# A change to a kernel

A Trainium2 kernel in Tile. Each change is traced through the code before it is run; then its result is given, and at the end why.

## The inputs

From the reference program:

~~~python
D_MODEL = 1024
BATCH = 1
SEQ = 256
DEPTH = 2
N_MIXERS = 3
D_HEAD = 64
ROT_DIM = D_HEAD // 4
ROPE_THETA = 500000.0
D_FF = 2816
PLE_DIM = 256
RMS_EPS = 1e-6
NEG_INF = -1e30
N_NORMS = 8
A_PAIRS = ((128, 1), (512, 4), (2048, 16))
A_HEADS = 8
A_BLOCK = 64
B_HEADS = 16
B_KV_HEADS = 4
B_RADIUS = 128
B_BLOCK = 128
C_HEADS = 16
GRID_W = 64
NA_ROWS = 8
NA_COLS = 16
NA_QC = 16
NA_KC = 2 * NA_QC
kernel_name = "hybrid_dilated_swa_natten_macaron"
_drawn_inputs = setup_inputs
def setup_inputs(seed: int = 0) -> dict:
    key = jax.random.key(seed)
    ks = jax.random.split(key, 16)
    f32 = jnp.float32
    def dense(k, shape, fan_in):
        return jax.random.normal(k, shape, f32) * (fan_in ** -0.5)
    n_a = len(range(0, DEPTH, N_MIXERS))
    n_b = len(range(1, DEPTH, N_MIXERS))
    n_c = len(range(2, DEPTH, N_MIXERS))
    ng = len(A_PAIRS)
    return {
        "x": jax.random.normal(ks[0], (BATCH, SEQ, D_MODEL), f32),
        "p": jax.random.normal(ks[1], (DEPTH, BATCH, SEQ, PLE_DIM), f32),
        "norm_g": 1.0 + 0.02 * jax.random.normal(ks[2], (DEPTH, N_NORMS, D_MODEL), f32),
        "ffn_wi": dense(ks[3], (DEPTH, 2, D_MODEL, 2 * D_FF), D_MODEL),
        "ffn_wo": dense(ks[4], (DEPTH, 2, D_FF, D_MODEL), D_FF),
        "ple_proj": dense(ks[5], (DEPTH, PLE_DIM, D_MODEL), PLE_DIM),
        "ple_gate": dense(ks[6], (DEPTH, D_MODEL, D_MODEL), D_MODEL),
        "a_wqkv": dense(ks[7], (n_a, D_MODEL, 3 * ng * A_HEADS * D_HEAD), D_MODEL),
        "a_wo": dense(ks[8], (n_a, A_HEADS * D_HEAD, D_MODEL), A_HEADS * D_HEAD),
        "b_wqkv": dense(ks[9], (n_b, D_MODEL, (B_HEADS + 2 * B_KV_HEADS) * D_HEAD), D_MODEL),
        "b_wo": dense(ks[10], (n_b, B_HEADS * D_HEAD, D_MODEL), B_HEADS * D_HEAD),
        "b_sink": 0.5 * jax.random.normal(ks[11], (n_b, B_HEADS), f32),
        "c_wqkv": dense(ks[12], (n_c, D_MODEL, 3 * C_HEADS * D_HEAD), D_MODEL),
        "c_wo": dense(ks[13], (n_c, C_HEADS * D_HEAD, D_MODEL), C_HEADS * D_HEAD),
        "c_rpb": 0.1 * jax.random.normal(ks[14], (n_c, C_HEADS, 2 * NA_ROWS - 1, 2 * NA_COLS - 1), f32),
    }
def setup_inputs(seed=0):
    import zlib
    import numpy as np
    out = dict(_drawn_inputs(seed))
    spreads = {}
    factors = {'b_sink': 8.0}
    for name, (base, spread) in spreads.items():
        noise = np.random.default_rng([zlib.crc32(name.encode()), seed]).standard_normal(out[name].shape)
        drawn = base * np.exp(spread * noise) if base else spread * noise
        out[name] = __import__('jax').numpy.asarray(drawn.astype(out[name].dtype))
    for name, factor in factors.items():
        out[name] = (out[name] * factor).astype(out[name].dtype)
    return out
~~~

## The kernel

This version passes the check below.

~~~python
from contextlib import ExitStack
import concourse.bass as bass
import concourse.tile as tile
from concourse import mybir
from concourse.masks import make_identity
from concourse._compat import with_exitstack
F32 = mybir.dt.float32
F32R = mybir.dt.float32r
I32 = mybir.dt.int32
AF = mybir.ActivationFunctionType
ALU = mybir.AluOpType
P = 128
D = 1024
KT = D // P
DFF = 2816
NJ = DFF // 256
DH = 64
EPS = 1e-6
PASSES = ((0, 0), (0, 1), (1, 0))
@with_exitstack
def trunk_kernel(ctx, tc, x, p, norm_g, ffn_wi, ffn_wo, ple_proj, ple_gate, a_wqkv, a_wo,
                 b_wqkv, b_wo, b_sink, rope, mask_a, mask_b, out):
    nc = tc.nc
    pool = lambda name, bufs, **kw: ctx.enter_context(tc.tile_pool(name=name, bufs=bufs, **kw))
    const = pool("const", 1)
    stat = pool("stat", 8)
    raws = pool("raws", 4)
    wts = pool("wts", 9)
    hgs = pool("hgs", 1)
    m4 = pool("m4", 11)
    w2 = pool("w2", 12)
    ps_y = pool("ps_y", 4, space=bass.MemoryType.PSUM)
    ps_a = pool("ps_a", 2, space=bass.MemoryType.PSUM)
    ps_t = pool("ps_t", 2, space=bass.MemoryType.PSUM)
    ident = const.tile([P, P], F32, name="ident")
    make_identity(nc, ident)
    h = [const.tile([P, D], F32, name=f"h{t}") for t in range(2)]
    def small():
        return stat.tile([P, 1], F32, name="small", tag="small", bufs=40)
    def w2_tile(shape, dt=F32):
        return w2.tile(shape, dt, name="w2t", tag="w2t")
    def m4_tile(shape, dt=F32):
        return m4.tile(shape, dt, name="m4t", tag="m4t")
    def bank(which, shape=(P, 512)):
        pl = {"y": ps_y, "a": ps_a, "t": ps_t}[which]
        return pl.tile(list(shape), F32, name=f"ps{which}", tag=f"ps{which}")
    def split(dst_hi, dst_lo, src):
        nc.scalar.copy(dst_hi, src)
        nc.vector.tensor_tensor(dst_lo, src, dst_hi.bitcast(F32), ALU.subtract)
    def weight(loads, later=False):
        raw = raws.tile([P, 1024], F32, name="raw", tag="raw")
        w = wts.tile([P, 2, 1024], F32R, name="w", tag="w")
        for dst, src in loads:
            nc.sync.dma_start(dst(raw), src)
        def halves():
            for i in range(0, 1024, 512):
                split(w[:, 0, i:i + 512], w[:, 1, i:i + 512], raw[:, i:i + 512])
            return w
        if later:
            return halves
        split(w[:, 0, :], w[:, 1, :], raw)
        return w
    def weight_kt2(src, c, cols, later=False):
        n = len(cols)
        wd = 512 // n
        v = src[c * 256:(c + 1) * 256, :].rearrange("(kt p) f -> p kt f", p=P)
        return weight([
            (lambda r, i=i: r.rearrange("p (kt f) -> p kt f", kt=2)[:, :, i * wd:(i + 1) * wd],
             v[:, :, c0:c0 + wd]) for i, c0 in enumerate(cols)], later)
    def weight_rows(src, k):
        return weight([(lambda r: r, src[k * P:(k + 1) * P, :])])
    def inv_rms(parts, factor):
        k = 256.0 / (3.0 * factor)
        accs = []
        for a in parts:
            junk = w2_tile([P, 512])
            s = small()
            nc.scalar.activation(junk, a, AF.Square, scale=k / 32.0, accum_out=s)
            accs.append(s)
        v, z0, t0, z1, t1, q, r = [small() for _ in range(7)]
        stt = nc.vector.scalar_tensor_tensor
        nc.vector.tensor_scalar(v, accs[0], accs[1], EPS * k * k, ALU.add, ALU.add)
        nc.vector.tensor_scalar(z0.bitcast(I32), v.bitcast(I32), -0.5, 1597463007.0 - 2.0 ** 31, ALU.mult, ALU.add)
        stt(t0, z0, z0, v, ALU.mult, ALU.mult)
        stt(z1, t0, -3.0, z0, ALU.add, ALU.mult)
        stt(t1, z1, z1, v, ALU.mult, ALU.mult)
        stt(q, t1, -40.0 / 3.0, t1, ALU.add, ALU.mult)
        stt(r, q, 80.0, z1, ALU.add, ALU.mult)
        return r
    def load_g(row):
        gb = const.tile([P, D], F32, name="gb", tag="gb", bufs=2)
        nc.sync.dma_start(gb, norm_g[row // 8, row % 8:row % 8 + 1, :].partition_broadcast(P))
        return gb
    class Act:
        def __init__(self, t, row):
            self.t, self.row, self.T = t, row, None
        def fin(self):
            if self.T is not None:
                return
            t = self.t
            self.T = hgs.tile([P, 2, D], F32R, name=f"hgT{t}", tag=f"hgT{t}")
            for q in range(2):
                pt = bank("t")
                for k in range(4):
                    kk = 4 * q + k
                    nc.tensor.transpose(pt[:, k * P:(k + 1) * P], h[t][:, kk * P:(kk + 1) * P], ident)
                hg = w2_tile([P, 4, P])
                nc.vector.tensor_tensor(hg, pt.rearrange("p (k q) -> p k q", k=4),
                                        gcol[:, 4 * q:4 * q + 4, self.row].unsqueeze(2).broadcast_to([P, 4, P]), ALU.mult)
                qs = slice(q * 512, (q + 1) * 512)
                split(self.T[:, 0, qs], self.T[:, 1, qs], hg.rearrange("p k q -> p (k q)"))
            self.rstd = inv_rms([h[t][:, 0:512], h[t][:, 512:1024]], 1.0)
    def boundary(t, y, gb, factor, row):
        yg = []
        for i in range(2):
            g = w2_tile([P, 512])
            nc.vector.tensor_tensor(g, y[i], gb[:, i * 512:(i + 1) * 512], ALU.mult)
            yg.append(g)
        r = inv_rms(y, factor)
        for i in range(2):
            s = slice(i * 512, (i + 1) * 512)
            nc.vector.scalar_tensor_tensor(h[t][:, s], yg[i], r, h[t][:, s], ALU.mult, ALU.add)
        if row is not None:
            return Act(t, row)
    def lhs(a, hl, k):
        return a.T[:, hl, k * P:(k + 1) * P]
    def nothing():
        pass
    def proj(ps, a, ws, mid=nothing, part=range(4)):
        a.fin()
        for c in part:
            for k in range(2):
                for n, (xh, wh) in enumerate(PASSES):
                    nc.tensor.matmul(ps, lhs(a, xh, 2 * c + k), ws[c][:, wh, k * 512:(k + 1) * 512],
                                     start=(c == 0 and k == 0 and n == 0), stop=(c == 3 and k == 1 and n == 2))
            if c == 1:
                mid()
    def rowprods(y, lhsf, ws, first=True, last=True, tail=2, after=None):
        n = len(ws)
        tail = min(tail, n) if last else 0
        def one(k, half):
            for i, (xh, wh) in enumerate(PASSES):
                nc.tensor.matmul(y[half], lhsf(k, xh), ws[k][:, wh, half * 512:(half + 1) * 512],
                                 start=(first and k == 0 and i == 0), stop=(last and k == n - 1 and i == 2))
        for k in range(n - tail):
            for half in range(2):
                one(k, half)
            if after:
                after(k)
        for half in range(2):
            for k in range(n - tail, n):
                one(k, half)
    def ffn(acts, wi, wo, gb, row, nxt, first=None):
        w1, w2s, sus, uT, y, fps = {}, {}, {}, {}, {}, {}
        if first:
            w1[0] = first
        def f1(t, j, mid=nothing, part=range(4)):
            if j not in w1:
                w1[j] = [weight_kt2(wi, c, (j * 256, DFF + j * 256)) for c in range(4)]
            if 0 in part:
                fps[t] = bank("a")
            ps = fps[t]
            proj(ps, acts[t], w1[j], mid, part)
            if 3 not in part:
                return
            su = w2_tile([P, 2, 256])
            nc.scalar.activation(su[:, 0, :], ps[:, 0:256], AF.Silu, scale=acts[t].rstd)
            nc.vector.scalar_tensor_tensor(su[:, 1, :], ps[:, 256:512], acts[t].rstd, su[:, 0, :],
                                           ALU.mult, ALU.mult)
            sus[t, j] = su
        def tr(t, j):
            su = sus.pop((t, j))
            pt = bank("t")
            for f in range(2):
                nc.tensor.transpose(pt[:, f * P:(f + 1) * P], su[:, 1, f * P:(f + 1) * P], ident)
            u = w2_tile([P, 2, 256], F32R)
            split(u[:, 0, :], u[:, 1, :], pt[:, 0:256])
            uT[t, j] = u
        def f2(t, j):
            if j not in w2s:
                w2s[j] = [weight_rows(wo, 2 * j + f) for f in range(2)]
            if j == 0:
                y[t] = [bank("y") for _ in range(2)]
            u = uT.pop((t, j))
            rowprods(y[t], lambda f, hl: u[:, hl, f * P:(f + 1) * P], w2s[j], j == 0, j == NJ - 1)
        f1(0, 0)
        f1(0, 1, acts[1].fin)
        tr(0, 0)
        f1(1, 0)
        tr(0, 1)
        f2(0, 0)
        f1(1, 1)
        tr(1, 0)
        f2(1, 0)
        for j in range(2, NJ - 1):
            f1(0, j)
            tr(1, j - 1)
            f1(1, j)
            tr(0, j)
            f2(0, j - 1)
            f2(1, j - 1)
        j = NJ - 1
        f1(0, j)
        tr(1, j - 1)
        f2(0, j - 1)
        tr(0, j)
        f1(1, j, part=(0, 1))
        f2(0, j)
        a0 = boundary(0, y[0], gb, 0.5, row)
        f1(1, j, part=(2, 3))
        f2(1, j - 1)
        nxt()
        tr(1, j)
        a0.fin()
        f2(1, j)
        a1 = boundary(1, y[1], gb, 0.5, row)
        return [a0, a1]
    rp = const.tile([P, 2, 32], F32, name="rp")
    def rope_(q, t, nh):
        v = q.rearrange("p (h d) -> p h d", d=DH)
        rt = w2_tile([P, 2, 8, 16])
        cc = rp[:, t, 0:16].unsqueeze(1).broadcast_to([P, nh, 16])
        sn = rp[:, t, 16:24].unsqueeze(1).broadcast_to([P, nh, 8])
        sp = rp[:, t, 24:32].unsqueeze(1).broadcast_to([P, nh, 8])
        a, b = rt[:, 0, 0:nh, :], rt[:, 1, 0:nh, :]
        nc.vector.tensor_tensor(b[:, :, 0:8], v[:, :, 8:16], sn, ALU.mult)
        nc.vector.tensor_tensor(b[:, :, 8:16], v[:, :, 0:8], sp, ALU.mult)
        nc.vector.tensor_tensor(a, v[:, :, 0:16], cc, ALU.mult)
        nc.vector.tensor_tensor(v[:, :, 0:16], a, b, ALU.add)
    def neg_scaled(a):
        r = small()
        nc.vector.tensor_scalar(r, a.rstd, -0.125, None, ALU.mult)
        return r
    def heads_T(src, dst, t, n):
        pt = bank("t")
        for i in range(n):
            nc.tensor.transpose(pt[:, i * P:(i + 1) * P], src[:, i * P:(i + 1) * P], ident)
        nc.scalar.copy(dst, pt[:, 0:n * P].rearrange("p (n q) -> p n q", n=n))
    def pv_out(o_ps, oT, slot):
        split(oT[:, 0, slot, :], oT[:, 1, slot, :], o_ps[:, 0:P])
    def transpose_p(sm_of, kts):
        pt = bank("t")
        for i, a in enumerate(kts):
            nc.tensor.transpose(pt[:, i * P:(i + 1) * P], sm_of(a), ident)
        pT = w2_tile([P, 4, P])
        nc.scalar.copy(pT, pt.rearrange("p (n q) -> p n q", n=4))
        return pT
    def out_proj(t, oTs, ws, y):
        rowprods(y, lambda k, hl: oTs[k // 4][:, hl, k % 4, :], ws)
    def mixer_a(acts, gb, row):
        msk = const.tile([P, 2, 512], F32, name="msk", tag="msk")
        nc.sync.dma_start(msk, mask_a.rearrange("(t p) k -> p t k", p=P))
        ns = {}
        def nscale(t):
            if t not in ns:
                ns[t] = neg_scaled(acts[t])
            return ns[t]
        V = {}
        qT, kT = {}, {}
        pend = []
        def flush():
            while pend:
                pend.pop()()
        def block(kind, g):
            ws = [weight_kt2(a_wqkv[0], c, ((kind * 3 + g) * 512,)) for c in range(4)]
            if kind == 2:
                dst = V[g] = m4_tile([P, 2, 512])
            else:
                dst = (qT, kT)[kind][g] = m4_tile([P, 4, 256])
            def one(t, mid=flush):
                ps = bank("a")
                proj(ps, acts[t], ws, mid)
                if kind == 2:
                    nc.scalar.activation(dst[:, t, :], ps, AF.Copy, scale=acts[t].rstd)
                    return
                q = w2_tile([P, 512])
                nc.scalar.activation(q, ps, AF.Copy, scale=nscale(t) if kind == 0 else acts[t].rstd)
                rope_(q, t, 8)
                pend.append(lambda: heads_T(q, dst[:, :, t * P:(t + 1) * P], t, 4))
            return one
        def scores(t, hd):
            rows = slice(64 * (hd % 2), 64 * (hd % 2) + 64)
            pr = hd // 2
            s = bank("y")
            qs = slice(t * P, (t + 1) * P)
            for g, (c0, ks) in enumerate(((0, slice(0, 256)), (256, qs), (384, qs))):
                n = ks.stop - ks.start
                nc.tensor.matmul(s[:, c0:c0 + n], qT[g][rows, pr, qs], kT[g][rows, pr, ks], start=True, stop=True)
            sm = w2_tile([P, 512])
            mn, den, rd = small(), small(), small()
            nc.vector.tensor_tensor_reduce(sm, s, msk[:, t, :], 1.0, 3e38, ALU.add, ALU.min, accum_out=mn)
            nc.scalar.activation(sm, sm, AF.Exp, scale=-1.0, bias=mn, accum_out=den)
            nc.vector.reciprocal(rd, den)
            nc.vector.tensor_scalar(sm, sm, rd, None, ALU.mult)
            return sm
        oT, o_ps = {}, {}
        pTs = {}
        def trans(t, hd):
            sm = sms.pop((t, hd))
            pTs[t, hd] = transpose_p(lambda i: sm[:, i * P:(i + 1) * P], range(4))
        def values(t, hd):
            pT = pTs.pop((t, hd))
            if hd % 2 == 0:
                o_ps[t] = bank("a")
            rows = slice(64 * (hd % 2), 64 * (hd % 2) + 64)
            for i, (g, kt) in enumerate(((0, 0), (0, 1), (1, t), (2, t))):
                nc.tensor.matmul(o_ps[t][rows, 0:P], V[g][:, kt, hd * DH:(hd + 1) * DH], pT[:, i, :],
                                 start=(i == 0), stop=(i == 3))
            if hd == 0:
                oT[t] = m4_tile([P, 2, 4, P], F32R)
            if hd % 2 == 1:
                pv_out(o_ps[t], oT[t], hd // 2)
        b0 = block(2, 0)
        b0(0)
        b1 = block(2, 1)
        b1(0, acts[1].fin)
        b0(1)
        b1(1)
        for g in range(3):
            for kind in range(2):
                b = block(kind, g)
                b(0)
                b(1)
        b = block(2, 2)
        b(0)
        sms = {}
        units = [(t, hd) for t in range(2) for hd in range(8)]
        def score(n):
            if n < len(units):
                sms[units[n]] = scores(*units[n])
        b(1, lambda: [score(n) for n in range(2)])
        return attend(units, score, trans, values, 2,
                      [lambda k=k: weight_rows(a_wo[0], k) for k in range(4)],
                      lambda t: [oT[t]], gb, row)
    def attend(units, score, trans, values, done, wload, oTs, gb, row):
        ahead = 4
        for n in range(done, ahead):
            score(n)
        trans(*units[0])
        res, ws = [], []
        def finish(t):
            if not ws:
                ws.extend(f() for f in wload)
            y = [bank("y") for _ in range(2)]
            out_proj(t, oTs(t), ws, y)
            res.append(boundary(t, y, gb, 1.0, row))
        for n, u in enumerate(units):
            score(n + ahead)
            if n + 1 < len(units):
                trans(*units[n + 1])
            values(*u)
            if n == 8:
                finish(0)
        res[0].fin()
        finish(1)
        return res
    def mixer_b(acts, gb, row):
        msk = const.tile([P, 2, 512], F32, name="msk", tag="msk")
        nc.sync.dma_start(msk[:, :, 0:256], mask_b.rearrange("(t p) k -> p t k", p=P))
        nsk = const.tile([P, 16], F32, name="nsk")
        nc.sync.dma_start(nsk, b_sink[0:1, :].partition_broadcast(P))
        nc.vector.tensor_scalar(nsk, nsk, -1.0, None, ALU.mult)
        ns = {}
        def nscale(t):
            if t not in ns:
                ns[t] = neg_scaled(acts[t])
            return ns[t]
        V = m4_tile([P, 2, 256])
        kT = m4_tile([P, 2, 256])
        qT = [m4_tile([P, 4, 256]) for _ in range(2)]
        pend = []
        def flush():
            while pend:
                pend.pop()()
        def kv_block():
            ws = [weight_kt2(b_wqkv[0], c, (1024,)) for c in range(4)]
            def one(t, mid=flush):
                ps = bank("a")
                proj(ps, acts[t], ws, mid)
                k = w2_tile([P, 512])
                nc.scalar.activation(k[:, 0:256], ps[:, 0:256], AF.Copy, scale=acts[t].rstd)
                nc.scalar.activation(V[:, t, :], ps[:, 256:512], AF.Copy, scale=acts[t].rstd)
                rope_(k[:, 0:256], t, 4)
                pend.append(lambda: heads_T(k, kT[:, :, t * P:(t + 1) * P], t, 2))
            return one
        def q_block(a):
            ws = [weight_kt2(b_wqkv[0], c, (a * 512,)) for c in range(4)]
            def one(t, mid=flush):
                ps = bank("a")
                proj(ps, acts[t], ws, mid)
                q = w2_tile([P, 512])
                nc.scalar.activation(q.rearrange("p (i u d) -> p u i d", u=2, d=DH),
                                     ps.rearrange("p (u i d) -> p u i d", u=2, d=DH),
                                     AF.Copy, scale=nscale(t))
                rope_(q, t, 8)
                pend.append(lambda: heads_T(q, qT[a][:, :, t * P:(t + 1) * P], t, 4))
            return one
        def scores(t, un):
            a, ih, u = un // 4, un // 2 % 2, un % 2
            s = bank("y")
            sm = w2_tile([P, 2, 257])
            mn = stat.tile([P, 2], F32, name="pair", tag="pair", bufs=12)
            den = stat.tile([P, 2], F32, name="pair", tag="pair", bufs=12)
            rd = stat.tile([P, 2], F32, name="pair", tag="pair", bufs=12)
            rows = slice(64 * u, 64 * u + 64)
            hd0 = 8 * a + 4 * u + 2 * ih
            for i in range(2):
                nc.tensor.matmul(s[:, i * 256:(i + 1) * 256], qT[a][rows, 2 * ih + i, t * P:(t + 1) * P],
                                 kT[rows, a, :], start=True, stop=True)
            nc.vector.tensor_copy(sm[:, :, 256], nsk[:, hd0:hd0 + 2])
            for i in range(2):
                nc.vector.tensor_tensor_reduce(sm[:, i, 0:256], s[:, i * 256:(i + 1) * 256], msk[:, t, 0:256], 1.0,
                                               nsk[:, hd0 + i:hd0 + i + 1], ALU.add, ALU.min,
                                               accum_out=mn[:, i:i + 1])
                nc.scalar.activation(sm[:, i, :], sm[:, i, :], AF.Exp, scale=-1.0, bias=mn[:, i:i + 1],
                                     accum_out=den[:, i:i + 1])
            nc.vector.reciprocal(rd, den)
            for i in range(2):
                nc.vector.tensor_scalar(sm[:, i, 0:256], sm[:, i, 0:256], rd[:, i:i + 1], None, ALU.mult)
            return sm
        oT, o_ps = {}, {}
        pTs = {}
        def trans(t, un):
            sm = sms.pop((t, un))
            pTs[t, un] = transpose_p(lambda n: sm[:, n // 2, (n % 2) * P:(n % 2 + 1) * P], range(4))
        def values(t, un):
            a, ih, u = un // 4, un // 2 % 2, un % 2
            pT = pTs.pop((t, un))
            if u == 0:
                o_ps[t] = bank("a")
            kv = 2 * a + u
            for i in range(2):
                for kt in range(2):
                    nc.tensor.matmul(o_ps[t][64 * u:64 * u + 64, i * P:(i + 1) * P], V[:, kt, kv * DH:(kv + 1) * DH],
                                     pT[:, 2 * i + kt, :], start=(kt == 0), stop=(kt == 1))
            if un % 4 == 0:
                oT[t, a] = m4_tile([P, 2, 4, P], F32R)
            if u == 1:
                o = oT[t, a]
                split(o[:, 0, 2 * ih:2 * ih + 2, :].rearrange("p n q -> p (n q)"),
                      o[:, 1, 2 * ih:2 * ih + 2, :].rearrange("p n q -> p (n q)"), o_ps[t][:, 0:256])
        def wo_pair(k):
            a, i = divmod(k, 4)
            r0 = (8 * a + i) * DH
            return weight([(lambda r, u=u: r[64 * u:64 * u + 64, :], b_wo[0, r0 + 256 * u:r0 + 256 * u + 64, :])
                           for u in range(2)])
        b0 = kv_block()
        b0(0)
        b1 = q_block(0)
        b1(0, acts[1].fin)
        b0(1)
        b1(1)
        b = q_block(1)
        b(0)
        units = [(t, un) for t in range(2) for un in range(8)]
        sms = {}
        def score(n):
            if n < len(units):
                sms[units[n]] = scores(*units[n])
        b(1, lambda: [score(n) for n in range(2)])
        flush()
        return attend(units, score, trans, values, 2, [lambda k=k: wo_pair(k) for k in range(8)],
                      lambda t: [oT[t, 0], oT[t, 1]], gb, row)
    def emb_load(layer):
        pin = w2_tile([P, 2, 256])
        load_tokens([pin[:, t, :] for t in range(2)], p[layer, 0])
        def prep():
            pt = bank("t")
            for k in range(2):
                for t in range(2):
                    c0 = k * 256 + t * P
                    nc.tensor.transpose(pt[:, c0:c0 + P], pin[:, t, k * P:(k + 1) * P], ident)
            pT = m4_tile([P, 2, 512], F32R)
            split(pT[:, 0, :], pT[:, 1, :], pt)
            return pT
        return prep
    def emb(layer, pT):
        ws = [weight_rows(ple_proj[layer], k) for k in range(2)]
        e = []
        for t in range(2):
            ps = [bank("a") for _ in range(2)]
            rowprods(ps, lambda k, hl: pT[:, hl, k * 256 + t * P:k * 256 + (t + 1) * P], ws)
            et = m4_tile([P, D])
            for i in range(2):
                nc.scalar.activation(et[:, i * 512:(i + 1) * 512], ps[i], AF.Copy, scale=0.5)
            e.append(et)
        return e
    def ple(acts, e, layer, gb, row):
        ws, res = [], []
        for t in range(2):
            acts[t].fin()
            if not ws:
                ws = [weight_rows(ple_gate[layer], k) for k in range(8)]
            z = [bank("y") for _ in range(2)]
            if t == 0:
                rowprods(z, lambda k, hl: lhs(acts[0], hl, k), ws,
                         after=lambda k: acts[1].fin() if k == 5 else None)
            else:
                rowprods(z, lambda k, hl: lhs(acts[1], hl, k), ws, tail=2 if row is not None else 8,
                         after=lambda k: res[0].fin() if k == 5 and row is not None else None)
            r = small()
            nc.vector.tensor_scalar(r, acts[t].rstd, 0.5, None, ALU.mult)
            vs = []
            for i in range(2):
                s = slice(i * 512, (i + 1) * 512)
                th = w2_tile([P, 512])
                nc.scalar.activation(th, z[i], AF.Tanh, scale=r)
                nc.vector.scalar_tensor_tensor(e[t][:, s], th, 1.0, e[t][:, s], ALU.add, ALU.mult)
                vs.append(e[t][:, s])
            res.append(boundary(t, vs, gb, 1.0, row))
            if row is None:
                store_tokens(t)
        return res
    def load_tokens(dsts, src):
        v = src.rearrange("(m r) d -> r m d", r=4)
        for t in range(2):
            for s in range(2):
                nc.sync.dma_start(dsts[t][64 * s:64 * s + 64, :], v[2 * t + s])
    def store_tokens(t):
        v = out[0].rearrange("(m r) d -> r m d", r=4)
        for s in range(2):
            nc.sync.dma_start(v[2 * t + s], h[t][64 * s:64 * s + 64, :])
    v = x[0].rearrange("(m r) d -> r m d", r=4)
    for r in range(2):
        nc.sync.dma_start(h[0][64 * r:64 * r + 64, :], v[r])
    gall = m4_tile([16, D])
    nc.sync.dma_start(gall, norm_g.rearrange("l n d -> (l n) d"))
    first = [weight_kt2(ffn_wi[0, 0], c, (0, DFF), later=True) for c in range(4)]
    for r in range(2):
        nc.sync.dma_start(h[1][64 * r:64 * r + 64, :], v[2 + r])
    gcol = const.tile([P, KT, 16], F32, name="gcol")
    pt = bank("t")
    for k in range(KT):
        nc.tensor.transpose(pt[:, 16 * k:16 * k + 16], gall[:, k * P:(k + 1) * P], ident[0:16, 0:16])
    nc.vector.tensor_copy(gcol.rearrange("p k n -> p (k n)"), pt[:, 0:16 * KT])
    acts = [Act(t, 0) for t in range(2)]
    acts[0].fin()
    first = [f() for f in first]
    load_tokens([rp[:, t, :] for t in range(2)], rope)
    for layer in range(2):
        b = 8 * layer
        acts = ffn(acts, ffn_wi[layer, 0], ffn_wo[layer, 0], load_g(b + 1), b + 2, nothing, None if layer else first)
        acts = (mixer_a if layer == 0 else mixer_b)(acts, load_g(b + 3), b + 4)
        box = []
        prep = emb_load(layer)
        acts = ffn(acts, ffn_wi[layer, 1], ffn_wo[layer, 1], load_g(b + 5), b + 6,
                   lambda: box.append(emb(layer, prep())))
        acts = ple(acts, box[0], layer, load_g(b + 7), b + 8 if layer == 0 else None)
_INS = ['x', 'p', 'norm_g', 'ffn_wi', 'ffn_wo', 'ple_proj', 'ple_gate', 'a_wqkv', 'a_wo', 'b_wqkv', 'b_wo', 'b_sink']
_OUT = (1, 256, 1024)
def _tables():
    import numpy as np
    n = 256
    pos = np.arange(n, dtype=np.float32)
    inv = np.float32(500000.0) ** (-np.arange(0, 16, 2, dtype=np.float32) / np.float32(16))
    ang = pos[:, None] * inv[None, :].astype(np.float32)
    c, s = np.cos(ang).astype(np.float32), np.sin(ang).astype(np.float32)
    rope = np.concatenate([c, c, -s, s], axis=1)
    order = np.concatenate([np.arange(r, n, 4) for r in range(4)])
    rel = order[None, :] - order[:, None]
    big = np.float32(1e30)
    zero = np.float32(0.0)
    own = np.stack([np.arange(128) + 128 * (i // 128) for i in range(n)])
    orel = np.take_along_axis(rel, own, axis=1)
    ma = np.concatenate([
        np.where(np.abs(rel) <= 64, zero, big),
        np.where((orel % 4 == 0) & (np.abs(orel) <= 256), zero, big),
        np.where((orel % 16 == 0) & (np.abs(orel) <= 1024), zero, big)], axis=1).astype(np.float32)
    mb = np.where(np.abs(rel) <= 128, zero, big).astype(np.float32)
    return {"rope": rope, "mask_a": ma, "mask_b": mb}
def kernel(**inputs):
    import numpy as _np
    import concourse.bacc as _bacc
    import concourse.tile as _tile
    from concourse.bass_utils import run_bass_kernel_spmd as _run
    nc = _bacc.Bacc("TRN2", target_bir_lowering=False, num_devices=1)
    arrays, args = {}, []
    for name, a in [(n, inputs[n]) for n in _INS] + list(_tables().items()):
        a = _np.ascontiguousarray(a)
        arrays[f"in_{name}_dram"] = a
        args.append(nc.dram_tensor(f"in_{name}_dram", a.shape, mybir.dt.from_np(a.dtype), kind="ExternalInput").ap())
    args.append(nc.dram_tensor("out_dram", _OUT, F32, kind="ExternalOutput").ap())
    with _tile.TileContext(nc) as tc:
        trunk_kernel(tc, *args)
    r = _run(nc, [arrays], core_ids=[0])
    return r.results[0]["out_dram"]
~~~

## The check

Each version is built for the chip and then run in the instruction-level simulator with its race detector on. The run must end, and the outputs must be finite and agree with the reference within bounds. A version can fail by a data race, a semaphore race, a deadlock, NaN or inf, wrong values, a read of memory that it has not written, or a refusal by the build. The simulator fills memory that was never written with NaN and refuses most reads of bytes that still belong to an earlier tile. Tile gives a tile its slot at its first write; tiles of one tag take their slots in the order in which the code first writes them, while other ready work may be reordered; a deadlock over slots is found when the kernel is built.

## Change 1, to the kernel above

~~~diff
--- before.py
+++ after.py
@@ -16,6 +16,8 @@
 NJ = DFF // 256
 DH = 64
 EPS = 1e-6
+LO = 512
+WARM = 9
 PASSES = ((0, 0), (0, 1), (1, 0))
 @with_exitstack
 def trunk_kernel(ctx, tc, x, p, norm_g, ffn_wi, ffn_wo, ple_proj, ple_gate, a_wqkv, a_wo,
@@ -58,7 +60,9 @@
             return w
         if later:
             return halves
-        split(w[:, 0, :], w[:, 1, :], raw)
+        nc.scalar.copy(w[:, 0, :], raw)
+        for i in range(0, 1024, LO):
+            nc.vector.tensor_tensor(w[:, 1, i:i + LO], raw[:, i:i + LO], w[:, 0, i:i + LO].bitcast(F32), ALU.subtract)
         return w
     def weight_kt2(src, c, cols, later=False):
         n = len(cols)
@@ -78,14 +82,14 @@
             nc.scalar.activation(junk, a, AF.Square, scale=k / 32.0, accum_out=s)
             accs.append(s)
         v, z0, t0, z1, t1, q, r = [small() for _ in range(7)]
-        stt = nc.vector.scalar_tensor_tensor
-        nc.vector.tensor_scalar(v, accs[0], accs[1], EPS * k * k, ALU.add, ALU.add)
-        nc.vector.tensor_scalar(z0.bitcast(I32), v.bitcast(I32), -0.5, 1597463007.0 - 2.0 ** 31, ALU.mult, ALU.add)
-        stt(t0, z0, z0, v, ALU.mult, ALU.mult)
-        stt(z1, t0, -3.0, z0, ALU.add, ALU.mult)
-        stt(t1, z1, z1, v, ALU.mult, ALU.mult)
-        stt(q, t1, -40.0 / 3.0, t1, ALU.add, ALU.mult)
-        stt(r, q, 80.0, z1, ALU.add, ALU.mult)
+        ts = nc.gpsimd.tensor_scalar
+        ts(v, accs[0], accs[1], EPS * k * k, ALU.add, ALU.add)
+        ts(z0.bitcast(I32), v.bitcast(I32), -0.5, 1597463007.0 - 2.0 ** 31, ALU.mult, ALU.add)
+        ts(t0, z0, z0, v, ALU.mult, ALU.mult)
+        ts(z1, t0, -3.0, z0, ALU.add, ALU.mult)
+        ts(t1, z1, z1, v, ALU.mult, ALU.mult)
+        ts(q, t1, -40.0 / 3.0, t1, ALU.add, ALU.mult)
+        ts(r, q, 80.0, z1, ALU.add, ALU.mult)
         return r
     def load_g(row):
         gb = const.tile([P, D], F32, name="gb", tag="gb", bufs=2)
@@ -93,12 +97,13 @@
         return gb
     class Act:
         def __init__(self, t, row):
-            self.t, self.row, self.T = t, row, None
+            self.t, self.row, self.T, self._rstd = t, row, None, None
         def fin(self):
             if self.T is not None:
                 return
             t = self.t
             self.T = hgs.tile([P, 2, D], F32R, name=f"hgT{t}", tag=f"hgT{t}")
+            hgs_ = []
             for q in range(2):
                 pt = bank("t")
                 for k in range(4):
@@ -107,9 +112,16 @@
                 hg = w2_tile([P, 4, P])
                 nc.vector.tensor_tensor(hg, pt.rearrange("p (k q) -> p k q", k=4),
                                         gcol[:, 4 * q:4 * q + 4, self.row].unsqueeze(2).broadcast_to([P, 4, P]), ALU.mult)
+                hgs_.append(hg)
+            for q, hg in enumerate(hgs_):
                 qs = slice(q * 512, (q + 1) * 512)
                 split(self.T[:, 0, qs], self.T[:, 1, qs], hg.rearrange("p k q -> p (k q)"))
-            self.rstd = inv_rms([h[t][:, 0:512], h[t][:, 512:1024]], 1.0)
+        @property
+        def rstd(self):
+            if self._rstd is None:
+                hh = h[self.t]
+                self._rstd = inv_rms([hh[:, 0:512], hh[:, 512:1024]], 1.0)
+            return self._rstd
     def boundary(t, y, gb, factor, row):
         yg = []
         for i in range(2):
@@ -126,8 +138,15 @@
         return a.T[:, hl, k * P:(k + 1) * P]
     def nothing():
         pass
-    def proj(ps, a, ws, mid=nothing, part=range(4)):
+    def proj(ps, a, ws, mid=nothing, part=range(4), hi_first=False):
         a.fin()
+        if hi_first:
+            order = [(kk, 0) for kk in range(8)] + [(kk, n) for kk in range(8) for n in (1, 2)]
+            for i, (kk, n) in enumerate(order):
+                xh, wh = PASSES[n]
+                nc.tensor.matmul(ps, lhs(a, xh, kk), ws[kk // 2][:, wh, (kk % 2) * 512:(kk % 2 + 1) * 512],
+                                 start=(i == 0), stop=(i == 23))
+            return
         for c in part:
             for k in range(2):
                 for n, (xh, wh) in enumerate(PASSES):
@@ -150,17 +169,17 @@
         for half in range(2):
             for k in range(n - tail, n):
                 one(k, half)
-    def ffn(acts, wi, wo, gb, row, nxt, first=None):
+    def ffn(acts, wi, wo, g_row, row, nxt, first=None):
         w1, w2s, sus, uT, y, fps = {}, {}, {}, {}, {}, {}
         if first:
-            w1[0] = first
+            w1[0] = first[0]
         def f1(t, j, mid=nothing, part=range(4)):
             if j not in w1:
                 w1[j] = [weight_kt2(wi, c, (j * 256, DFF + j * 256)) for c in range(4)]
             if 0 in part:
                 fps[t] = bank("a")
             ps = fps[t]
-            proj(ps, acts[t], w1[j], mid, part)
+            proj(ps, acts[t], w1[j], mid, part, first is not None and t == 0 and j == 0)
             if 3 not in part:
                 return
             su = w2_tile([P, 2, 256])
@@ -185,6 +204,8 @@
             rowprods(y[t], lambda f, hl: u[:, hl, f * P:(f + 1) * P], w2s[j], j == 0, j == NJ - 1)
         f1(0, 0)
         f1(0, 1, acts[1].fin)
+        if first:
+            first[1].close()
         tr(0, 0)
         f1(1, 0)
         tr(0, 1)
@@ -199,6 +220,10 @@
             tr(0, j)
             f2(0, j - 1)
             f2(1, j - 1)
+            if j == 2:
+                gb = load_g(g_row)
+                if first:
+                    load_tokens([rp[:, t, :] for t in range(2)], rope)
         j = NJ - 1
         f1(0, j)
         tr(1, j - 1)
@@ -332,7 +357,7 @@
         return attend(units, score, trans, values, 2,
                       [lambda k=k: weight_rows(a_wo[0], k) for k in range(4)],
                       lambda t: [oT[t]], gb, row)
-    def attend(units, score, trans, values, done, wload, oTs, gb, row):
+    def attend(units, score, trans, values, done, wload, oTs, gb, row, flush=nothing):
         ahead = 4
         for n in range(done, ahead):
             score(n)
@@ -346,6 +371,8 @@
             res.append(boundary(t, y, gb, 1.0, row))
         for n, u in enumerate(units):
             score(n + ahead)
+            if n == 1:
+                flush()
             if n + 1 < len(units):
                 trans(*units[n + 1])
             values(*u)
@@ -458,9 +485,8 @@
             if n < len(units):
                 sms[units[n]] = scores(*units[n])
         b(1, lambda: [score(n) for n in range(2)])
-        flush()
         return attend(units, score, trans, values, 2, [lambda k=k: wo_pair(k) for k in range(8)],
-                      lambda t: [oT[t, 0], oT[t, 1]], gb, row)
+                      lambda t: [oT[t, 0], oT[t, 1]], gb, row, flush)
     def emb_load(layer):
         pin = w2_tile([P, 2, 256])
         load_tokens([pin[:, t, :] for t in range(2)], p[layer, 0])
@@ -478,11 +504,15 @@
         ws = [weight_rows(ple_proj[layer], k) for k in range(2)]
         e = []
         for t in range(2):
-            ps = [bank("a") for _ in range(2)]
-            rowprods(ps, lambda k, hl: pT[:, hl, k * 256 + t * P:k * 256 + (t + 1) * P], ws)
             et = m4_tile([P, D])
             for i in range(2):
-                nc.scalar.activation(et[:, i * 512:(i + 1) * 512], ps[i], AF.Copy, scale=0.5)
+                ps = bank("a")
+                for k in range(2):
+                    for n, (xh, wh) in enumerate(PASSES):
+                        nc.tensor.matmul(ps, pT[:, xh, k * 256 + t * P:k * 256 + (t + 1) * P],
+                                         ws[k][:, wh, i * 512:(i + 1) * 512],
+                                         start=(k == 0 and n == 0), stop=(k == 1 and n == 2))
+                nc.scalar.activation(et[:, i * 512:(i + 1) * 512], ps, AF.Copy, scale=0.5)
             e.append(et)
         return e
     def ple(acts, e, layer, gb, row):
@@ -518,32 +548,45 @@
                 nc.sync.dma_start(dsts[t][64 * s:64 * s + 64, :], v[2 * t + s])
     def store_tokens(t):
         v = out[0].rearrange("(m r) d -> r m d", r=4)
-        for s in range(2):
-            nc.sync.dma_start(v[2 * t + s], h[t][64 * s:64 * s + 64, :])
+        for i in range(2):
+            for s in range(2):
+                c = slice(i * 512, (i + 1) * 512)
+                nc.sync.dma_start(v[2 * t + s][:, c], h[t][64 * s:64 * s + 64, c])
     v = x[0].rearrange("(m r) d -> r m d", r=4)
-    for r in range(2):
-        nc.sync.dma_start(h[0][64 * r:64 * r + 64, :], v[r])
     gall = m4_tile([16, D])
     nc.sync.dma_start(gall, norm_g.rearrange("l n d -> (l n) d"))
+    for i in range(2):
+        for r in range(2):
+            nc.sync.dma_start(h[0][64 * r:64 * r + 64, i * 512:(i + 1) * 512], v[r][:, i * 512:(i + 1) * 512])
     first = [weight_kt2(ffn_wi[0, 0], c, (0, DFF), later=True) for c in range(4)]
     for r in range(2):
         nc.sync.dma_start(h[1][64 * r:64 * r + 64, :], v[2 + r])
     gcol = const.tile([P, KT, 16], F32, name="gcol")
-    pt = bank("t")
-    for k in range(KT):
-        nc.tensor.transpose(pt[:, 16 * k:16 * k + 16], gall[:, k * P:(k + 1) * P], ident[0:16, 0:16])
-    nc.vector.tensor_copy(gcol.rearrange("p k n -> p (k n)"), pt[:, 0:16 * KT])
     acts = [Act(t, 0) for t in range(2)]
-    acts[0].fin()
-    first = [f() for f in first]
-    load_tokens([rp[:, t, :] for t in range(2)], rope)
+    E = mybir.EngineType
+    start = ExitStack()
+    start.enter_context(tc.manual_schedule(engines={E.PE}))
+    with tc.manual_schedule(engines={E.DVE, E.Activation}):
+        warm = small()
+        nc.vector.memset(warm, 0.0)
+        nc.scalar.activation(warm, warm, AF.Silu)
+        pw = bank("a")
+        for i in range(WARM):
+            nc.tensor.matmul(pw[:, 0:P], ident, ident, start=True, stop=True)
+        pt = bank("t")
+        for k in range(KT):
+            nc.tensor.transpose(pt[:, 16 * k:16 * k + 16], gall[:, k * P:(k + 1) * P], ident[0:16, 0:16])
+        nc.vector.tensor_copy(gcol.rearrange("p k n -> p (k n)"), pt[:, 0:16 * KT])
+        acts[0].fin()
+        first = [f() for f in first]
+        acts[0].rstd
     for layer in range(2):
         b = 8 * layer
-        acts = ffn(acts, ffn_wi[layer, 0], ffn_wo[layer, 0], load_g(b + 1), b + 2, nothing, None if layer else first)
+        acts = ffn(acts, ffn_wi[layer, 0], ffn_wo[layer, 0], b + 1, b + 2, nothing, None if layer else (first, start))
         acts = (mixer_a if layer == 0 else mixer_b)(acts, load_g(b + 3), b + 4)
         box = []
         prep = emb_load(layer)
-        acts = ffn(acts, ffn_wi[layer, 1], ffn_wo[layer, 1], load_g(b + 5), b + 6,
+        acts = ffn(acts, ffn_wi[layer, 1], ffn_wo[layer, 1], b + 5, b + 6,
                    lambda: box.append(emb(layer, prep())))
         acts = ple(acts, box[0], layer, load_g(b + 7), b + 8 if layer == 0 else None)
 _INS = ['x', 'p', 'norm_g', 'ffn_wi', 'ffn_wo', 'ple_proj', 'ple_gate', 'a_wqkv', 'a_wo', 'b_wqkv', 'b_wo', 'b_sink']
~~~

### Trace

1. Hunks in order.
- `LO`, `WARM`: constants.
- `weight`: the low half of `w` is written in two 512-column subtracts; tags `raw`, `w`.
- `inv_rms`: all seven steps move to `nc.gpsimd.tensor_scalar`; tag `small`.
- `Act`: both multiplies come before both splits (two live `w2t`, two `pst`); `rstd` becomes lazy and reads `h[t]` at first use.
- `proj`: `hi_first` order of 24 matmuls into one `psa` bank.
- `ffn`: `first` is `(weights, start)`; `start` closes after `f1(0, 1)`; `gb` and `rp` load at `j == 2`.
- `attend`/`mixer_b`: `flush()` moves to `n == 1`; `qT[1]`.
- `emb`: one `psa` bank at a time.
- `store_tokens`, `h[0]` load: split by column halves.
- Prologue: manual schedules on PE, DVE, Activation; `warm`; nine matmuls into `pw`; `acts[0].rstd`.

2. `weight`. `i` = 0, 512 covers columns 0:1024; each subtract reads `w[:, 0, ...]`, written whole by the copy. Same values as `split`.

3. `inv_rms`, arithmetic. `stt(t0, z0, z0, v, mult, mult)` gave (z0·z0)·v; `ts(t0, z0, z0, v, ...)` gives (z0·s1)·s2 with s1 = z0, s2 = v as `[P, 1]` scalars. All operands are `[P, 1]`, so z1 = (t0−3)·z0, q = (t1−40/3)·t1, r = (q+80)·z1 are unchanged in form.

4. `inv_rms`, legality. Is PSUM touched? In `inv_rms`, the `y` of `boundary` goes only to `nc.scalar.activation`; GpSimd sees `small` tiles from `stat`, which is SBUF. Do cores read each other's partitions? Every operand spans 0:128 with the same mapping, so each core reads what it wrote, and Tile adds the waits for `accs`. Does the int32 step keep its meaning? The Trainium skill, "GPSIMD Engine Reference", states that the ordinary elementwise path computes in fp32, with native integer add named only for tensor-tensor on one integer dtype. This step has float immediates: −0.5·bits + (1597463007 − 2^31) lies near −1.1e9 for v near 1 (bits about 1.07e9), inside int32. A last-bit rounding difference in the seed is removed by the two refinement steps. Whether GpSimd accepts two per-partition scalars, or an immediate first and a tile second, the Trainium skill does not say; this stays an open build risk, with no printed line showing a refusal.

5. Lazy `rstd`: is `h[t]` updated between `fin` and the first read of `rstd`? `h[t]` is written only in `boundary`.
- `ffn`: `f1(0, 0)` reads `acts[0].rstd`, `f1(1, 0)` reads `acts[1].rstd`, both long before `boundary(0, ...)`. Later uses are cached, including `f1(1, 10, part=(2, 3))`.
- `mixer_a`: `b0(0)` and `b0(1)` read `acts[t].rstd` in the `kind == 2` activation; `mixer_b`: `kv_block` does the same.
- `ple`: `tensor_scalar(r, acts[t].rstd, 0.5, ...)` precedes `boundary(t, ...)`, and `boundary(0)` leaves `h[1]` alone.
Each `Act` thus sees the `h` its transposes saw.

6. Slots of `small`, 40. A cached `rstd` lives through its phase. Each `inv_rms` takes 9 tiles. In `mixer_a`, each `scores` takes 3, 48 over 16 units, while `rstd` and `ns` have their last readers in the projection blocks. At `b(1, ...)` of `block(2, 2)`, two scores (6 tiles) come before the last read of `acts[1].rstd`; tiles made since: 2 `ns` plus 6, far under 40. In `ffn`, `acts[1].rstd` outlives one `boundary` (9). The total count is that of the old code plus `warm`; only the position shifts later.

7. Slots of `w2t`, 12. `fin` holds two `hg` until their splits, which need only the `hgT` slot, as before. The `junk` tiles now appear inside `f1` after `su`: su, two junk, each released after its activation. In `mixer_b` the pending `q` stays live until `n == 1`. Count at the peak: `q`, sm0..sm3, pT0 (sm0 freed), sm4, pT1, values(0), sm5, then `flush`. Live at most q, sm1..sm5, two pT: 8 of 12.

8. Moved `flush`: who reads `qT[1][:, :, 128:256]` first? `b(1, ...)` runs `score(0)`, `score(1)` as `mid`, so the pending entry from `b(0)`, `qT[1]` for t = 0, is not flushed there. After `b(1)`, `pend` holds two entries: `qT[1]` t = 0 and `qT[1]` t = 1. This corrects step 7: two `q` tiles are pending, 9 of 12, still within the pool.

9. The reader of `qT[1]` for t = 0. `a = un // 4`, so units 0..3 use `qT[0]`, and unit 4, `(0, 4)`, uses `qT[1][rows, 0, 0:128]`. Was it flushed earlier? Sequence: `b0(0)` flush (empty), pend kT0; `b1(0, acts[1].fin)` no flush, pend q0t0; `b0(1)` flush, pend kT1; `b1(1)` flush, pend q0t1; `b(0)` flush, then `pend.append` q1t0; `b(1, lambda)` no flush, pend q1t1. The old `flush()` after it wrote both. Now `attend` runs `score(2)`, `score(3)`, `trans(0)`, then n = 0: `score(0 + 4)`, which traces `nc.tensor.matmul(..., qT[1][rows, 2 * ih + i, 0:128], kT[rows, 1, :])`. At n = 1, `score(5)` also precedes `flush()`. No instruction has written any byte of `qT[1]` at that point; its only writer is `heads_T` inside the flush. Units 4 and 5 read a tile before its first write, on every schedule, and the later write is ordered after the reads. The tile has no slot before its first write, so the builder may stop here; what it does with such a read is not printed. Otherwise the matmul reads bytes that are unwritten or belong to an earlier `m4t` tile, which the simulator refuses.

10. `hi_first`. Pairs (kk, n) cover 8 × 3 = 24 products, `start` at i = 0, `stop` at i = 23; `mid` is `nothing` for `f1(0, 0)`. The sum is complete.

11. `gb`, `rp`. `range(2, 10)` includes j = 2, so `gb` is bound before `boundary`. Tag `gb`, 2 slots: each load needs the slot of the load two back, whose readers finished a phase earlier. `rp` is written in layer 0's first `ffn`, before `rope_`.

12. `emb`. Per half, six matmuls with `start` on the first, then the evacuating activation; one `psa` bank live.

13. Prologue. `pw` is written by PE and never read; `warm` is memset before Silu. Program order on each engine follows the dataflow. The inner `with` closes before `start`, properly nested; `manual_schedule` is not described in the printed lines. Loads and stores cover rows and columns 0:512, 512:1024 fully.

14. Weighing. Layer 0 shows no fault. The GpSimd operand forms and `manual_schedule` are possible build refusals, unproven. Step 9 is certain: `score(4)` in `mixer_b` reads `qT[1]` before any write. The forecast is a read of unwritten memory, with a build stop on the same read as the runner-up.

Verdict before the run: it reads memory that it has not written, or goes out of bounds (chance of passing: 3 in 100).

### Result

The version read memory that it had not written, or went out of bounds.

~~~text
RuntimeError: Attempt to read data for sbuf tensor m4t_6732 (id: 1053) accessed memory that's potentially conflicting with
  - m4t_2490 (line 45, id: 367)
~~~

## Trying a fix

Step 9 found it: `m4t_6732` (id 1053) fits `qT[1]`, read by `score(4)`; `m4t_2490` (id 367), made at line 45 in `m4_tile`, would be the slot's earlier occupant. `flush()` must precede `score(n + ahead)` at `n == 0`, still deferred behind `trans(*units[0])`.

~~~diff
--- before.py
+++ after.py
@@ -371,7 +371,7 @@
             res.append(boundary(t, y, gb, 1.0, row))
         for n, u in enumerate(units):
+            if n == 0:
+                flush()
             score(n + ahead)
-            if n == 1:
-                flush()
             if n + 1 < len(units):
                 trans(*units[n + 1])
~~~

Both halves of `qT[1]` are now written before units 4 and 5 read the t = 0 half, while the flush still follows scores 0 to 3 and the first transposes. At the flush two `q`, four `sm` and one `pT` hold 7 of 12 `w2t` slots, and `qT[1]` takes its `m4t` slot before any `oT` of the mixer. `mixer_a` passes no flush and has none pending. Later GpSimd steps or the prologue could still hide a fault. Chance of passing: 88 in 100.

The patched version passed the check.

The run confirms that the read of `qT[1]` is gone and that nothing hidden behind it fails the check; the patched version was not run on a chip. It cures the fault: the write now precedes its readers. It gives up part of the deferral, tracing scores 4 and 5 behind the pending transposes. `mixer_a` passes no `flush` and needs no mending. The prologue and GpSimd hunks were not tested alone. The try's count of seven `w2t` slots includes `sm0`, whose last readers were traced in `trans(*units[0])`; the tiles that still have readers ahead at the flush are two `q`, `sm1` to `sm3` and one `pT`, six of 12.

## Why change 1 failed

For most reads, those of the matmul here included, the write of every byte that a read takes must be traced before that read; by default a read traced earlier does not wait for that write. The rule comes from the code and the check's stated terms. Before the change, the `flush()` ahead of `attend` emptied `pend`, so both halves of `qT[1]` were written first. A chip would be harmed too (not run): heads 8, 9, 12 and 13 of token tile 0 would be scored from wrong queries.

The trace in hindsight. The forecast before the run was right, and step 9 decided it; step 8 had already corrected step 7's count of pending `q` tiles. Step 7 also places the `junk` tiles after `su`; the `tile()` call for `su` comes first, but its first write takes `rstd` as its scale, so the `junk` tiles take their slots before it, which changes no result. Step 5 says that `h[t]` is written only in `boundary`; the prologue's loads write it too, but they are traced before the first `fin`, so its conclusion stands. The runs settle the open doubts: the build accepted the early read (step 9), the GpSimd scalar forms (step 4) and `manual_schedule` (step 13), the last of which rested on lines not printed. The patched version keeps those GpSimd and schedule lines, and its outputs agree with the reference within bounds in the simulator.

To carry over. When a flush of deferred writes is moved later, list every entry pending at the old position, including those left by calls that override the default flush hook, and find each entry's first reader in trace order, counting the look-ahead of the loop.
